# A change to a kernel

A Trainium2 kernel in raw Bass. Each change is traced through the code before it is run; then its result is given, and at the end why.

## The inputs

From the reference program:

~~~python
D_MODEL = 1024
BATCH = 1
SEQ = 256
DEPTH = 1
LRU_W = 256
LRU_BLOCKS = 4
LRU_BLOCK_W = LRU_W // LRU_BLOCKS
LRU_C = 8.0
CONV_W = 4
MLSTM_HEADS = 4
MLSTM_HEAD_DIM = 64
MLSTM_W = MLSTM_HEADS * MLSTM_HEAD_DIM
MLSTM_CHUNK = 64
SB_HEADS = 4
SB_HEAD_DIM = 64
SB_W = SB_HEADS * SB_HEAD_DIM
SB_BLOCK = 128
FF = ((8 * D_MODEL // 3 + 255) // 256) * 256
EPS = 1e-6
SPLIT_SIZES = (LRU_W, LRU_W, 2 * MLSTM_W, MLSTM_W, MLSTM_W, MLSTM_HEADS, MLSTM_HEADS,
               SB_W, SB_W, SB_W, D_MODEL, D_MODEL, D_MODEL)
IN_COLS = sum(SPLIT_SIZES)
MIX_WIDTH = D_MODEL
HEAD_DIM = 64
A_WIDTH = D_MODEL // 4
B_WIDTH = D_MODEL // 2
C_WIDTH = D_MODEL // 4
A_HEADS = A_WIDTH // HEAD_DIM
B_HEADS = B_WIDTH // HEAD_DIM
C_GROUPS = C_WIDTH // HEAD_DIM
IN_COLS_2 = 2 * A_WIDTH + 3 * B_WIDTH + 2 * C_WIDTH
CHUNK = 128
MOBA_BLOCK = 256
MOBA_TOPK = 3
Q_BLK = 64
CONV_WIDTH = 31
MEM_LEN = 256
X_HEADS = 4
X_HEAD_DIM = D_MODEL // X_HEADS
D_FF = 4 * D_MODEL
def setup_inputs(seed=0):
    out = dict(first_inputs(seed))
    for name, value in second_inputs(seed + 1).items():
        if name != "x":
            out[name + "_2"] = value
    return out
def setup_inputs(seed=0):
    import zlib
    import numpy as np
    out = dict(_drawn_inputs(seed))
    spreads = {}
    factors = {'norm_mix_g': 3.277,
     'lru_ba': 8.0,
     'lru_bx': 8.0,
     'mlstm_ig_b': 8.0,
     'norm_ffn_g': 3.388,
     'gate_ln_g_2': 3.015,
     'gate_ln_b_2': 7.552,
     'b_s_2': 5.675,
     'b_dw_2': 2.877,
     'conv_gn_b_2': 5.012}
    for name, (base, spread) in spreads.items():
        noise = np.random.default_rng([zlib.crc32(name.encode()), seed]).standard_normal(out[name].shape)
        drawn = base * np.exp(spread * noise) if base else spread * noise
        out[name] = __import__('jax').numpy.asarray(drawn.astype(out[name].dtype))
    for name, factor in factors.items():
        out[name] = (out[name] * factor).astype(out[name].dtype)
    return out
~~~

## The kernel

This version passes the check below. Parts that the changes do not touch are left out, as marked.

~~~python
from contextlib import ExitStack
import math
import concourse.bass as bass
from concourse import mybir
P = 128
T = 256
TT = T // P
D = 1024
KD = D // P
F1 = 2816
F2 = 4096
NB = 512
EPS = 1e-6
RAW = 3
SPLIT = 3
ARENA = 17466
LEAD = 2
GROUP = 2048
# ... lines 19 to 36 left out
def plan_weights(w):
    groups, chunks = [], {}
    def add(key, src, row0, kts, cols, view):
        ids = []
        per = GROUP // view
        for k in range(0, kts, per):
            nk = min(per, kts - k)
            dmas = [(src, row0 + k * P, nk, d, c, n) for d, c, n in cols]
            groups.append((dmas, view, nk, max(d + n for d, _, n in cols)))
            ids.append((len(groups) - 1, list(range(k, k + nk))))
        chunks[key] = ids
    win = w["w_in"]
    for key, cols in (("lru", [(0, 0, 512)]), ("qk", [(0, 512, 512)]), ("ifsv", [(0, 1536, 8), (8, 2056, 256)]),
                      ("vo", [(0, 1024, 512)]), ("sqk", [(0, 1544, 512)])):
        add(key, win, 0, KD, cols, NB)
    for c in range(6):
        add(("gate", c), win, 0, KD, [(0, 2312 + c * NB, NB)], NB)
    for b, name in enumerate(("w_out_lru", "w_out_mlstm", "w_out_sb")):
        add(("branch", b), w[name], 0, 2, [(0, 0, D)], D)
    for key, row in (("wo_top", 0), ("wo_bottom", 4 * P)):
        for c in range(2):
            add((key, c), w["w_o"], row, 4, [(0, c * NB, NB)], NB)
    n1 = F1 // 256
    for c in range(n1 + 1):
        if c < n1:
            add(("up1", c), w["w_ffn_in"], 0, KD, [(0, c * 256, 256), (256, F1 + c * 256, 256)], NB)
        if c >= 1:
            add(("down1", c - 1), w["w_ffn_out"], (c - 1) * 256, 2, [(0, 0, D)], D)
    def add_kv(c):
        add(("kv", c), w["w_xkv_2"], 0, KD, [(0, c * NB, NB)], NB)
    add_kv(0)
    for key, c in (("zc", 2048), ("q2", 512), ("k2", 1024), ("za", 0), ("v2", 1536)):
        add(key, w["w_in_2"], 0, KD, [(0, c, NB)], NB)
    for c in range(1, 3):
        add_kv(c)
    for key, row in (("mix_top", 0), ("mix_bottom", 4 * P)):
        for c in range(2):
            add((key, c), w["w_out_2"], row, 4, [(0, c * NB, NB)], NB)
    add_kv(3)
    for c in range(2):
        add(("xq", c), w["w_xq_2"], 0, KD, [(0, c * NB, NB)], NB)
    for c in range(2):
        add(("xo", c), w["w_xo_2"], 0, KD, [(0, c * NB, NB)], NB)
    n2 = F2 // NB
    for c in range(n2 + 1):
        if c < n2:
            add(("up2", c), w["w_ff1_2"], 0, KD, [(0, c * NB, NB)], NB)
        if c >= 1:
            add(("down2", c - 1), w["w_ff2_2"], (c - 1) * NB, 4, [(0, 0, D)], D)
    return groups, chunks
class Semaphores:
    def __init__(self, new):
# ... lines 89 to 103 left out
        self.gate_w = new("gate_w")
        self.gate_w_zero = new("gate_w_zero")
        self.gn_mean = new("gn_mean")
        self.gn_sd = new("gn_sd")
        self.gn_sq = new("gn_sq")
        self.gn_t = new("gn_t")
        self.gn_var = new("gn_var")
        self.gn_y = new("gn_y")
        self.gn_z = new("gn_z")
        self.hid_a = new("hid_a")
        self.hid_h = new("hid_h")
        self.hid_hl = new("hid_hl")
        self.hid_t = new("hid_t")
        self.ident = new("ident")
        self.if_rows = new("if_rows")
        self.if_turned = new("if_turned")
        self.ifsv_in = new("ifsv_in")
        self.kv_in = new("kv_in")
        self.lam_e = new("lam_e")
        self.ln_in = new("ln_in")
# ... lines 124 to 131 stand in the diff
        self.lru_in = new("lru_in")
        self.lru_sqrt = new("lru_sqrt")
        self.lru_t = new("lru_t")
        self.lru_tg = new("lru_tg")
        self.lru_z = new("lru_z")
        self.m_bc = new("m_bc")
        self.m_conv = new("m_conv")
        self.m_e = new("m_e")
        self.m_e_masked = new("m_e_masked")
        self.m_p = new("m_p")
        self.m_qk = new("m_qk")
        self.m_s = new("m_s")
        self.m_stab = new("m_stab")
        self.m_tanh = new("m_tanh")
        self.m_turned = new("m_turned")
        self.m_y = new("m_y")
        self.m_yb = new("m_yb")
        self.mem_in = new("mem_in")
        self.merge = new("merge")
        self.merged = new("merged")
# ... lines 152 to 186 left out
        self.w_high = new("w_high")
        self.w_used = new("w_used")
# ... lines 189 to 193 left out
        self.x_max = new("x_max")
# ... lines 195 to 214 left out
def two_blocks(nc, w, out):
    groups, chunks = plan_weights(w)
    n_groups = len(groups)
    ctx = ExitStack()
    with ctx:
# ... lines 220 to 223 left out
        raw = [sb(f"raw{s}", [P, GROUP]) for s in range(RAW)]
        high = [sb(f"high{s}", [P, GROUP], F32R) for s in range(SPLIT)]
        low = [sb(f"low{s}", [P, GROUP], F32R) for s in range(SPLIT)]
# ... lines 227 to 308 left out
        q2 = carve(4, T)
        k2 = carve(4, T)
        v2 = carve(TT, NB)
        zg = carve(TT, NB)
        vn = carve(TT, T)
        dist = carve(DIAG)
        glu = carve(2, T + DW_TAPS - 1)
        cv = carve(2, T)
        cx = carve(2 * T)
        cs = carve(2 * T)
        ln_g = carve(T)
        ln_b = carve(T)
        top[0] = attn
        post_junk = carve(TT, D)
        top[0] = attn
        x_p = carve(4, TT, T)
        x_pt = carve(4, TT, T)
        x_q = carve(KD, T)
        bank = [ctx.enter_context(nc.psum_tensor(f"bank{i}", [P, NB], F32)) for i in range(8)]
        sem = Semaphores(lambda name: ctx.enter_context(nc.semaphore(name)))
# ... lines 329 to 340 stand in the diff
        def split_of(kt, is_mem):
            if is_mem:
                return hid_h[kt // 4][:, kt % 4, :], hid_l[kt // 4][:, kt % 4, :]
            return act_h[:, kt, :], act_l[:, kt, :]
        def branch_of(b):
            return (hid1_h[b], hid1_l[b]) if b < 2 else (act_h[:, 4:6, :], act_l[:, 4:6, :])
        def hidden_of(c, first_ffn):
            return (hid1_h[c % 2], hid1_l[c % 2]) if first_ffn else (hid_h[c % 2], hid_l[c % 2])
        def col(name, i=0):
            return vec[:, VEC_OFF[name] + i:VEC_OFF[name] + i + 1]
        def f32(ap):
            return ap.bitcast(F32)
        def in2(ap):
            return ap.rearrange("p (a b) -> p a b", a=2)
        TURN_BANK = (4, 5, 6, 7), (5, 6, 7, 4)
        NORM_GAIN = ["norm_mix_g", "norm_ffn_g", "pre_mix_g_2", "mem_g_2", "pre_x_g_2", "pre_ffn_g_2"]
        X_READY_END = 4 + 4 + 2 + 3 * TT
        FINAL, POST = 6, 7
        SQRT_2_PI = math.sqrt(2 / math.pi)
        block = ctx.enter_context(nc.Block())
        class Count:
            def __init__(self):
                self.steps, self.counts, self.used, self.pairs = 0, {}, 0, 0
# ... lines 364 to 369 left out
            def pair(self, back=0):
                i = 2 * ((self.pairs - 1 - back) % 2)
                return bank[i], bank[i + 1]
            def groups_of(self, key, mode):
                for g, kts in chunks[key]:
                    yield g, kts
                    self.used += 1
                self.pairs += {"W": 2, "F": 0}.get(mode, 1)
        @block.sync
        def _(sp):
            sp.dma_start(vec_rows[0:KD, :], w["norm_mix_g"].rearrange("(r c) -> r c", c=P)).then_inc(sem.gain_in, 16)
            sp.dma_start(x[:, 1, :], w["x"][P:T, :]).then_inc(sem.x1_in, 16)
            for g, (dmas, view, nk, width) in enumerate(groups):
                if g == RAW:
                    for name, n in VEC_A[1:]:
                        sp.dma_start(vec_rows[VEC_OFF[name]:VEC_OFF[name] + n, :], w[name].rearrange("(r c) -> r c", c=P))\
                          .then_inc(sem.vec_in, 16)
                    sp.dma_start(dw_rows[0:DW_ROWS, :], w["w_dw_2"].rearrange("(r c) -> r c", c=P)).then_inc(sem.dw_in, 16)
                    for i, name in enumerate(("mlstm_ig_b", "mlstm_fg_b")):
                        sp.dma_start(if_bias[:, i:i + 1], w[name].rearrange("(a b) -> a b", b=1)).then_inc(sem.bias_in, 16)
                if g == RAW + 2:
                    sp.wait_ge(sem.gate_w_zero, 1)
                    for i, name in enumerate(("lru_wa", "lru_wx")):
                        for k in range(4):
# ... lines 394 to 400 stand in the diff
                                 src[row:row + n * P, c:c + cw].rearrange("(k p) n -> p k n", p=P))\
                      .then_inc(raw_in[g % RAW], 16)
            for t in range(TT):
                sp.wait_ge(sem.x_ready, X_READY_END - TT + 1 + t)
                sp.dma_start(out[t * P:(t + 1) * P, :], x[:, t, :]).then_inc(sem.stored, 16)
            sp.wait_ge(sem.stored, 16 * TT)
# ... lines 407 to 424 stand in the diff
                    pool.tensor_scalar(v, sums[:, t, 0:1], sums[:, t, 1:2], EPS, ALU.add, ALU.add)\
                        .then_inc(sem.pool_step, 1)
                else:
                    pool.tensor_scalar(v, sums[:, t, 0:1], EPS, None, ALU.add).then_inc(sem.pool_step, 1)
                pool.wait_ge(sem.pool_step, me.step())
                pool.tensor_tensor(rstd[:, 2 * k + t:2 * k + t + 1], v, neg_half[:, 0:1], ALU.pow)\
                    .then_inc(sem.rstd, 1)
            def setup():
                pool.memset(ident[:, :], 0.0).then_inc(sem.pool_step, 1)
                pool.wait_ge(sem.pool_step, me.step())
                pool.affine_select(out=ident[:, :], in_=ident[:, :], compare_op=ALU.not_equal, fill=1.0, base=0,
                                   pattern=[[-1, P]], channel_multiplier=1).then_inc(sem.ident, 1)
                pool.memset(neg_half[:, :], -0.5).then_inc(sem.pool_step, 1)
                pool.wait_ge(sem.pool_step, me.step())
            def constants():
                pool.memset(gate_w[0], 0.0)
                pool.memset(gate_w[1], 0.0).then_inc(sem.gate_w_zero, 1)
                pool.memset(neg_tri, -1.0).then_inc(sem.pool_step, 1)
                pool.wait_ge(sem.pool_step, me.step())
                pool.affine_select(out=neg_tri, in_=neg_tri, compare_op=ALU.is_ge, fill=0.0, base=0,
# ... lines 445 to 480 left out
                          allow_small_or_imprecise_dtypes=True).then_inc(sem.pool_step, 1)
                pool.wait_ge(sem.pool_step, me.step())
                for a in (0, 2 * P):
                    pool.affine_select(out=dist[:, a:a + P], in_=dist[:, a:a + P], compare_op=ALU.is_ge,
                                       fill=-1e30, base=0, pattern=[[-1, P]], channel_multiplier=1)\
                        .then_inc(sem.dist, 1)
            def ln_rstd():
                pool.wait_ge(sem.ln_stat, me.seen("ln_stat", 2))
                v = tiny[:, 17:20:2]
                pool.tensor_scalar(v, v, EPS, None, ALU.add).then_inc(sem.pool_step, 1)
                pool.wait_ge(sem.pool_step, me.step())
                pool.tensor_tensor(rstd[:, 24:26], v, neg_half[:, 0:2], ALU.pow).then_inc(sem.ln_rstd, 1)
            def merge_1():
                for c in range(2):
                    for t in range(TT):
                        pool.wait_ge(sem.merge, 4 + 2 * c + t + 1)
                        m = xn[:, t, c * NB:(c + 1) * NB]
                        pool.tensor_tensor(m, m, share_1[2 * c + t], ALU.add).then_inc(sem.merged_1, 1)
            def post_norm(i):
# ... lines 500 to 574 stand in the diff
            me = Count()
            split = [0]
            def f(dst, src, func, **k):
                return act.activation(dst, src, func, **k)
            def split_high(upto):
                while split[0] < min(upto, n_groups):
                    g = split[0]
                    split[0] += 1
                    act.wait_ge(raw_in[g % RAW], arrived(g))
                    if g >= SPLIT:
                        act.wait_ge(sem.w_used, g - SPLIT + 1)
                    f(part(high, g), part(raw, g), ACT.Copy).then_inc(sem.w_high, 1)
            def setup():
                act.dma_start(x[:, 0, :], w["x"][0:P, :]).then_inc(sem.x_in, 16)
            def load_row(name):
                act.dma_start(row_g[:, :], w[name].partition_broadcast(P)).then_inc(sem.row_in, 16)
            def gain_0():
                act.wait_ge(sem.gain_turned, 1)
                f(vec[:, 0:KD], bank[4][:, 0:KD], ACT.Copy).then_inc(sem.vec_out, 1)
                act.wait_ge(sem.vec_out, me.seen("vec_out"))
# ... lines 595 to 638 left out
            def norm_split(n):
                if n != 3:
                    act.wait_ge(sem.w_used, me.used)
# ... lines 642 to 651 left out
            def copy_pair(d0, d1, done, scale=1.0, func=ACT.Copy):
                act.wait_ge(sem.w_used, me.used)
# ... lines 654 to 663 left out
            def ifsv_in():
                act.wait_ge(sem.w_used, me.used)
# ... lines 666 to 668 left out
            def vo_in():
                act.wait_ge(sem.w_used, me.used)
# ... lines 671 to 673 left out
            def sqk_in():
                act.wait_ge(sem.w_used, me.used)
# ... lines 676 to 739 left out
            def high_of_branch(b):
                act.wait_ge((sem.y_a, sem.y_b, sem.y_c)[b], 1)
                if b == 2:
                    act.wait_ge(sem.w_used, me.used)
                f(flat(branch_of(b)[0]), flat(y[:, 2 * b:2 * b + 2, :]), ACT.Copy).then_inc(sem.act_h, 1)
            def turn_merged(c):
                if c == 0:
                    act.wait_ge(sem.w_used, me.used)
# ... lines 748 to 751 left out
            def hidden1(c):
                act.wait_ge(sem.w_used, me.used)
                b0, _ = me.pair()
# ... lines 755 to 757 left out
            def hidden2(c):
                act.wait_ge(sem.w_used, me.used)
# ... lines 760 to 769 left out
            def qk2_in(i):
                d = (q2, k2)[i]
# ... lines 772 to 778 left out
            def zc_in():
                act.wait_ge(sem.w_used, me.used)
# ... lines 781 to 805 left out
            def post_in(c):
                for t, b in enumerate(me.pair()):
                    if c == 1 and t == 0:
                        act.wait_ge(sem.tile0_used, me.seen("tile0_used"))
                    else:
                        act.wait_ge(sem.w_used, me.used)
                    square(b[:, :], t, c, post_junk[:, t, c * NB:(c + 1) * NB], sem.post_sum)
            def post_acc():
                for t in range(TT):
                    if t == 0:
                        act.wait_ge(sem.tile0_used, me.seen("tile0_used"))
                    else:
                        act.wait_ge(sem.w_used, me.used)
# ... lines 819 to 822 left out
            def x_exp(i):
                for h in (2 * i, 2 * i + 1):
                    act.wait_ge(sem.x_max, me.seen("x_max"))
# ... lines 826 to 834 left out
            def x_out(i):
                act.wait_ge(sem.w_used, me.used)
# ... lines 837 to 839 left out
            def ahead_of(key, mode, hold=False):
                for g, _ in me.groups_of(key, mode):
                    if not (hold and g == chunks[key][-1][0]):
                        split_high(g + LEAD + 1)
            def ahead_of_half(key, i):
                split_high(chunks[key][i][0] + LEAD + 1)
                me.used += 1
                me.pairs += i
# ... lines 848 to 853 left out
            ahead_of("lru", "C")
            copy_pair(lru_x[:, :, 3:], lru_g, sem.lru_in)
            vectors()
            ahead_of("qk", "C")
            copy_pair(m_x[:, 0:2, 3:], m_x[:, 2:4, 3:], sem.qk_in)
            ahead_of("ifsv", "T")
            ifsv_in()
            if_rows()
            ahead_of("vo", "T")
            vo_in()
            lru_gates()
            ahead_of("sqk", "C")
# ... lines 866 to 868 left out
            ahead_of(("gate", 0), "T")
            gate_in(0)
            lru_scan()
            ahead_of(("gate", 1), "T")
            gate_in(1)
            ahead_of(("gate", 2), "T")
# ... lines 875 to 877 left out
            ahead_of(("gate", 3), "T")
# ... lines 879 to 883 left out
            ahead_of(("gate", 4), "T")
# ... lines 885 to 887 left out
            ahead_of(("gate", 5), "T")
            gate_in(5)
            high_of_branch(2)
            for b in range(3):
                ahead_of(("branch", b), "W")
            for c in range(2):
                turn_merged(c)
                ahead_of(("wo_top", c), "T")
            for c in range(2):
                ahead_of(("wo_bottom", c), "T")
            norm(1)
            n1 = F1 // 256
            for c in range(n1 + 1):
                if c < n1:
                    ahead_of(("up1", c), "C")
                    hidden1(c)
                if c >= 1:
                    ahead_of(("down1", c - 1), "F")
            norm_stat(FINAL)
            norm_stat(2)
            ahead_of(("kv", 0), "C")
            norm_split(2)
            kv_in(0)
            ahead_of("zc", "C")
            zc_in()
            ahead_of("q2", "C")
            qk2_in(0)
            ahead_of("k2", "C")
            qk2_in(1)
            spatial_w_out()
            ahead_of("za", "T")
            moba_exp(0)
            ahead_of_half("v2", 0)
            za_in()
            ahead_of_half("v2", 1)
            moba_exp(1)
            copy_pair(v2[:, 0, :], v2[:, 1, :], sem.v2_in)
            ahead_of_half(("kv", 1), 0)
            moba_turned(0)
            ahead_of_half(("kv", 1), 1)
            kv_in(1)
            high_of_bank(1, bank[4], sem.mo_o)
            ahead_of(("kv", 2), "T")
# ... lines 931 to 934 left out
            ahead_of(("mix_top", 0), "T")
# ... lines 936 to 938 left out
            ahead_of(("mix_top", 1), "T")
            high_of_bank(2, bank[5], sem.mo_o)
            for c in range(2):
                ahead_of(("mix_bottom", c), "T")
                post_in(c)
            norm_stat(4)
            ahead_of(("kv", 3), "T")
            norm_split(4)
            kv_in(3)
            ahead_of(("xq", 0), "C")
            xq_in(0)
            ahead_of_half(("xq", 1), 0)
            x_exp(0)
            ahead_of_half(("xq", 1), 1)
# ... lines 953 to 958 left out
            for c in range(2):
                ahead_of(("xo", c), "T", hold=c == 1)
                post_in(c)
            norm_stat(5)
            split_high(me.used + LEAD)
            norm_split(5)
            n2 = F2 // NB
            for c in range(n2 + 1):
                if c < n2:
                    ahead_of(("up2", c), "C")
                    hidden2(c)
                if c >= 1:
                    ahead_of(("down2", c - 1), "F")
            post_acc()
        @block.vector
        def _(dve):
            me = Count()
            split = [0]
            stt, ts, tt = dve.scalar_tensor_tensor, dve.tensor_scalar, dve.tensor_tensor
            MUL, ADD, SUB, MAX, MIN = ALU.mult, ALU.add, ALU.subtract, ALU.max, ALU.min
            def split_low(upto):
# ... lines 980 to 991 stand in the diff
                dve.memset(m_v[:, :, :, 64:65], 1.0)
                dve.memset(ones4[0:4], 1.0).then_inc(sem.dve_step, 1)
                dve.wait_ge(sem.dve_step, me.step())
            def vectors():
                dve.wait_ge(sem.lam_e, me.seen("lam_e"))
                e, s_, p_, q_ = tiny[:, 2:4], tiny[:, 4:6], tiny[:, 6:8], tiny[:, 14:16]
                ts(s_, e, 2.0, None, ADD).then_inc(sem.dve_step, 1)
                dve.wait_ge(sem.dve_step, me.step())
                dve.reciprocal(s_, s_).then_inc(sem.dve_step, 1)
                dve.wait_ge(sem.dve_step, me.step())
                tt(s_, s_, e, MUL).then_inc(sem.dve_step, 1)
                dve.wait_ge(sem.dve_step, me.step())
                tt(p_, s_, s_, MUL).then_inc(sem.dve_step, 1)
                dve.wait_ge(sem.dve_step, me.step())
                ts(q_, p_, 1 / 15, None, MUL).then_inc(sem.dve_step, 1)
                dve.wait_ge(sem.dve_step, me.step())
                for k in (13, 11, 9, 7, 5, 3):
                    stt(q_, q_, 1 / k, p_, ADD, MUL).then_inc(sem.dve_step, 1)
                    dve.wait_ge(sem.dve_step, me.step())
# ... lines 1011 to 1024 left out
            def norm_split(n):
                for q in range(4):
                    dve.wait_ge(sem.act_h, me.seen("act_h"))
                    for k in range(2):
                        kt = 2 * q + k
                        h_, l_ = split_of(kt, n == 3)
                        ins = stt(l_, bank[4 + q][:, k * T:(k + 1) * T], col(NORM_GAIN[n], kt), f32(h_), MUL, SUB)
# ... lines 1032 to 1059 left out
            def if_rows():
# ... lines 1061 to 1066 left out
                stt(r[0], r[0], 0.0, r[2], MIN, SUB).then_inc(sem.dve_step, 1)
# ... lines 1068 to 1070 left out
                tt(r[1], r[1], r[3], SUB).then_inc(sem.dve_step, 1)
# ... lines 1072 to 1074 left out
                tt(r[5], r[3], r[4], ADD).then_inc(sem.m_stab, 1)
# ... lines 1076 to 1090 left out
            def mlstm_out():
                dve.wait_ge(sem.m_y, me.seen("m_y"))
                dve.wait_ge(sem.vo_in, me.seen("vo_in", 2))
                for t in range(TT):
# ... lines 1095 to 1100 left out
                    tt(den, den, cols[:, 1, t, :], MAX).then_inc(sem.dve_step, 1)
# ... lines 1102 to 1105 left out
                    tt(out_t, b[:, :, 0:64], den.unsqueeze(2).broadcast_to([P, 4, 64]), MUL).then_inc(sem.dve_step, 1)
                    dve.wait_ge(sem.dve_step, me.step())
                    stt(m_tmp[:, t, :], m_o[:, t, :], 1.0, m_tmp[:, t, :], ADD, MUL).then_inc(sem.m_yb, 1)
            def lru_scan():
# ... lines 1110 to 1116 left out
                tt(l_s, l_s, l_u, MUL).then_inc(sem.dve_step, 1)
# ... lines 1118 to 1123 left out
                tt(xa, lru_g, lru_g, MUL).then_inc(sem.dve_step, 1)
# ... lines 1125 to 1127 left out
                tt(xa, xa, lru_g, MUL).then_inc(sem.lru_gelu, 1)
# ... lines 1129 to 1136 left out
            def low_of_branch(b):
                dve.wait_ge(sem.act_h, me.seen("act_h"))
                h_, l_ = branch_of(b)
                tt(flat(l_), flat(y[:, 2 * b:2 * b + 2, :]), f32(flat(h_)), SUB).then_inc(sem.act_hl, 1)
            def merge(b):
                for c in range(2):
                    if c == 0:
                        dve.wait_ge(sem.half_used, me.seen("half_used"))
                    else:
                        dve.wait_ge(sem.w_used, me.used)
# ... lines 1147 to 1151 left out
                    if b == 2:
                        if c == 1:
                            turn_merged(0)
                        for t in range(TT):
# ... lines 1156 to 1158 left out
                            tt(m, m, share_2[2 * c + t], ADD).then_inc(sem.merged, 1)
            def low_of_bank(q, scale=1.0, b=None):
                dve.wait_ge(sem.act_h, me.seen("act_h"))
                stt(flat(act_l[:, 2 * q:2 * q + 2, :]), (b or bank[4 + q])[:, :], scale,
                    f32(flat(act_h[:, 2 * q:2 * q + 2, :])), MUL, SUB).then_inc(sem.act_hl, 1)
# ... lines 1164 to 1169 left out
            def wait_tile(t, split):
                if split and t == 0:
                    dve.wait_ge(sem.tile0_used, me.seen("tile0_used"))
                else:
                    dve.wait_ge(sem.w_used, me.used)
            def add_x(c):
                for t, b in enumerate(me.pair()):
                    wait_tile(t, c == 1)
                    o = x[:, t, c * NB:(c + 1) * NB]
                    tt(o, b[:, :], o, ADD).then_inc(sem.x_ready, 1)
            def add_acc():
                for t in range(TT):
                    wait_tile(t, True)
                    for c in range(2):
                        o = x[:, t, c * NB:(c + 1) * NB]
                        tt(o, bank[4 + 2 * t + c][:, :], o, ADD).then_inc(sem.x_ready, 1)
            def hidden1(c):
# ... lines 1187 to 1193 left out
                tt(flat(hl), h_val, f32(flat(hh)), SUB).then_inc(sem.hid_hl, 1)
                dve.wait_ge(sem.hid_hl, me.seen("hid_hl"))
            def hidden2(c):
                for b in range(2):
                    dve.wait_ge(sem.hid_t, me.seen("hid_t"))
                    tt(h_val, h_act, h_act, MUL).then_inc(sem.hid_a, 1)
                    dve.wait_ge(sem.hid_h, me.seen("hid_h"))
                    hl = flat(hid_l[c % 2][:, 2 * b:2 * b + 2, :])
                    tt(hl, h_val, f32(flat(hid_h[c % 2][:, 2 * b:2 * b + 2, :])), SUB).then_inc(sem.hid_hl, 1)
# ... lines 1203 to 1210 left out
            def ln_apply():
                dve.wait_ge(sem.ln_rstd, me.seen("ln_rstd"))
                dve.wait_ge(sem.ln_in, me.seen("ln_in", 32))
                for t in range(TT):
                    ts(vn[:, t, :], zg[:, t, T:2 * T], tiny[:, 16 + 2 * t:17 + 2 * t], rstd[:, 24 + t:25 + t],
                            SUB, MUL).then_inc(sem.dve_step, 1)
                    dve.wait_ge(sem.dve_step, me.step())
                    tt(vn[:, t, :], vn[:, t, :], ln_g, MUL).then_inc(sem.dve_step, 1)
                    dve.wait_ge(sem.dve_step, me.step())
                    tt(vn[:, t, :], vn[:, t, :], ln_b, ADD).then_inc(sem.vn, 1)
# ... lines 1221 to 1264 left out
            def group_mean():
                dve.wait_ge(sem.gn_mean, me.seen("gn_mean"))
                tt(cx, flat(cv), bank[6][:, :], SUB).then_inc(sem.dve_step, 1)
                dve.wait_ge(sem.dve_step, me.step())
                tt(cs, cx, cx, MUL).then_inc(sem.gn_sq, 1)
            def group_norm():
# ... lines 1271 to 1273 left out
                tt(cx, cx, cs, MUL).then_inc(sem.dve_step, 1)
# ... lines 1275 to 1281 left out
            def group_norm_low():
                dve.wait_ge(sem.act_h, me.seen("act_h"))
                stt(flat(act_l[:, 6:8, :]), cx, 0.5, f32(flat(act_h[:, 6:8, :])), MUL, SUB).then_inc(sem.act_hl, 1)
            def gain(b, t, c):
# ... lines 1286 to 1289 left out
                tt(xn[:, t, cut], b[:, :], row_g[:, cut], MUL).then_inc(sem.zg, 1)
# ... lines 1291 to 1301 left out
                    add_normed(i, t)
            def post_acc(i):
                for t in range(TT):
                    for c in range(2):
                        gain(bank[4 + 2 * t + c], t, c)
                    add_normed(i, t)
            def x_max(i):
                for h in (2 * i, 2 * i + 1):
                    dve.wait_ge(sem.x_s, me.seen("x_s"))
                    dve.tensor_reduce(neg_max[:, 2 * h:2 * h + 2], in2(bank[4 + h][:, :]), AX.X, MAX, negate=True)\
                        .then_inc(sem.x_max, 1)
            def x_norm(i):
                for h in (2 * i, 2 * i + 1):
                    dve.wait_ge(sem.x_p, me.seen("x_p"))
                    dve.reciprocal(soft[:, 2 * h:2 * h + 2], soft[:, 2 * h:2 * h + 2]).then_inc(sem.dve_step, 1)
                    dve.wait_ge(sem.dve_step, me.step())
                    for t in range(TT):
                        ins = ts(x_p[:, h, t, :], x_p[:, h, t, :], soft[:, 2 * h + t:2 * h + t + 1], None, MUL)
                    ins.then_inc(sem.x_n, 1)
            def ahead_of(key, mode, hold=False):
# ... lines 1322 to 1327 stand in the diff
            norm_split(0)
            ahead_of("lru", "C")
            lru_conv()
            vectors()
            ahead_of("qk", "C")
            ahead_of("ifsv", "T")
            if_rows()
            ahead_of("vo", "T")
            ahead_of("sqk", "C")
            mlstm_cols()
            mlstm_qk()
            ahead_of(("gate", 0), "T")
            lru_scan()
            mlstm_scores()
            ahead_of(("gate", 1), "T")
            mlstm_out()
            ahead_of(("gate", 2), "T")
            sb_scores()
            ahead_of(("gate", 3), "T")
            for b in range(2):
                low_of_branch(b)
            ahead_of(("gate", 4), "T")
            norm(3)
            ahead_of(("gate", 5), "T")
            low_of_branch(2)
            for b in range(3):
                ahead_of(("branch", b), "W", hold=b != 1)
                merge(b)
            ahead_of(("wo_top", 0), "T")
            turn_merged(1)
            ahead_of(("wo_top", 1), "T")
            for c in range(2):
                ahead_of(("wo_bottom", c), "T", hold=c == 1)
                add_x(c)
            norm_diag(1)
            split_low(me.used + LEAD)
            norm_split(1)
            n1 = F1 // 256
            for c in range(n1 + 1):
                if c < n1:
                    ahead_of(("up1", c), "C")
                    hidden1(c)
                if c >= 1:
                    ahead_of(("down1", c - 1), "F")
# ... lines 1372 to 1374 left out
            ahead_of(("kv", 0), "C")
            norm_split(2)
            ahead_of("zc", "C")
            zc_in()
            ahead_of("q2", "C")
            conv_dw(0, 8)
            ahead_of("k2", "C")
            conv_dw(8, 17)
            ahead_of("za", "T")
# ... lines 1384 to 1386 left out
            ahead_of("v2", "T")
# ... lines 1388 to 1391 left out
            conv_dw(24, 28)
            ahead_of(("kv", 1), "C")
            conv_dw(28, DW_TAPS)
            conv_bias()
            moba_norm(1)
            ahead_of(("kv", 2), "T")
            low_of_bank(1, b=bank[4])
            group_mean()
            spatial()
            low_of_bank(0, b=bank[7])
            group_norm()
            ahead_of(("mix_top", 0), "T")
            group_silu()
            group_norm_low()
            ahead_of(("mix_top", 1), "T")
            low_of_bank(2, b=bank[5])
            ahead_of(("mix_bottom", 0), "T")
            post_first()
            ahead_of(("mix_bottom", 1), "T")
            post_last(0)
# ... lines 1412 to 1422 stand in the diff
            ahead_of(("xo", 1), "T", hold=True)
            post_last(1)
            norm_diag(5)
            split_low(me.used + LEAD)
            norm_split(5)
            n2 = F2 // NB
            for c in range(n2 + 1):
                if c < n2:
                    ahead_of(("up2", c), "C")
                    hidden2(c)
                if c >= 1:
                    ahead_of(("down2", c - 1), "F")
            post_acc(2)
        @block.tensor
        def _(pe):
            me = Count()
            def mm(dst, lhs, rhs, start=True, stop=True, loose=True):
                return pe.matmul(dst, lhs, rhs, start=start, stop=stop, skip_group_check=loose)
            def mm3(dst, lhs_h, lhs_l, rhs_h, rhs_l, start, stop):
                mm(dst, lhs_l, rhs_h, start, False)
                mm(dst, lhs_h, rhs_l, False, False)
                return mm(dst, lhs_h, rhs_h, False, stop)
            def products(key, mode, c=0, width=NB, fresh=False, tile0=False, first=True, last=True, kt0=0, is_mem=False,
                         between=None, back_first=False):
                parity = me.pairs % 2
                ids = chunks[key]
                n_kt = sum(len(kts) for _, kts in ids)
# ... lines 1450 to 1456 stand in the diff
                    if back_first:
                        tiles = tiles[2:] + tiles[:2]
                    order = [(j, kt, t) for j, kt in tiles for t in range(TT)]
                    if by_tile:
                        order = [(j, kt, t) for t in range(TT) for j, kt in tiles]
                    for j, kt, t in order:
                        s0 = kt == 0 and first
                        s1 = kts[-1] == n_kt - 1 and kt == tiles[-1][1] and last
                        tok = slice(t * P, (t + 1) * P)
                        if fresh and t == 0 and kt % 2 == 0:
                            pe.wait_ge(sem.act_hl, me.seen("act_hl"))
                        if mode == "F":
                            in_h, in_l = (half[:, kt, :] for half in hidden_of(c, key[0] == "down1"))
                        else:
                            in_h, in_l = split_of(kt0 + kt, is_mem)
                        if mode == "T":
                            ins = mm3(bank[2 * parity + t][:, 0:width], in_h[:, tok], in_l[:, tok],
                                      wh[:, j, 0:width], wl[:, j, 0:width], s0, s1)
                        elif mode == "C":
                            for i in (2 * t, 2 * t + 1):
                                ch = slice(i * P, (i + 1) * P)
                                o = (i % 2) * T
                                ins = mm3(bank[2 * parity + i // 2][:, o:o + T], wh[:, j, ch], wl[:, j, ch],
                                          in_h, in_l, s0 and o == 0, s1)
                        else:
                            for n in range(2):
                                ins = mm3(bank[4 + 2 * t + n][:, :], in_h[:, tok], in_l[:, tok],
                                          wh[:, j, n * NB:(n + 1) * NB], wl[:, j, n * NB:(n + 1) * NB], s0, s1)
                        if by_tile and t == 0 and s1:
                            ins.then_inc(sem.tile0_used, 1)
                    ins.then_inc(sem.w_used, 1)
# ... lines 1488 to 1494 stand in the diff
                            pe.wait_ge(sem.merge, 4 * (b - 1) + 2 * n + 2)
                        elif n:
                            pe.wait_ge(sem.gate_in, 12)
                        cut = slice(n * NB, (n + 1) * NB)
                        for t in range(TT):
                            tok = slice(t * P, (t + 1) * P)
                            for kt in kts:
                                in_h, in_l = branch_of(b)
                                ins = mm3(bank[2 * ((parity + n) % 2) + t][:, :], in_h[:, kt, tok], in_l[:, kt, tok],
                                          wh[:, kt, cut], wl[:, kt, cut], kt == 0, kt == kts[-1])
                        ins.then_inc((sem.half_used, sem.w_used)[n], 1)
            def turn(dst, src):
                n = src.shape[0]
                return pe.transpose(dst, src, ident[0:n, 0:n])
            def keep_warm(n, spare=5):
                for i in range(n):
                    mm(bank[spare][:, 0:P], ident[:, :], ident[:, :])
            def gain_0():
                pe.wait_ge(sem.ident, me.seen("ident"))
# ... lines 1514 to 1622 left out
            def moba_scores(i):
                if i == 1:
                    pe.wait_ge(sem.mo_sc, me.seen("mo_sc", 4))
                for h in range(4 * i, 4 * i + 4):
# ... lines 1627 to 1630 left out
                    mm(b[:, 0:P], q2[q, h // 2, 0:P], k2[q, h // 2, 0:P])
                    mm(b[:, P:DIAG], q2[q, h // 2, P:T], k2[q, h // 2, :], start=False).then_inc(sem.mo_s, 1)
# ... lines 1633 to 1638 left out
            def moba_values(i, b):
                for h in range(4):
                    ins = weighted(b[:, (h // 2) * T:(h // 2 + 1) * T], v2, pt, 4 * i + h, h, h < 2)
# ... lines 1642 to 1682 left out
            products("lru", "C", fresh=True)
            vectors()
            products("qk", "C")
            pe.wait_ge(sem.lru_in, 2)
            products("ifsv", "T", width=264)
            if_rows()
            pe.wait_ge(sem.qk_in, 2)
            products("vo", "T")
            lru_gates()
            pe.wait_ge(sem.ifsv_in, 2)
            products("sqk", "C")
            mlstm_cols()
            pe.wait_ge(sem.vo_in, 2)
            products(("gate", 0), "T")
            mlstm_scores()
            pe.wait_ge(sem.sqk_in, 2)
            products(("gate", 1), "T")
            mlstm_out()
            pe.wait_ge(sem.gate_in, 2)
            products(("gate", 2), "T")
# ... lines 1703 to 1705 left out
            products(("gate", 3), "T")
            sb_sums()
            pe.wait_ge(sem.gate_in, 6)
            products(("gate", 4), "T")
# ... lines 1710 to 1714 left out
            products(("gate", 5), "T")
# ... lines 1716 to 1719 left out
            for c in range(2):
                turn_merged(c)
                pe.wait_ge(sem.merge, 10 + 2 * c)
                products(("wo_top", c), "T", fresh=c == 0, last=False)
            for c in range(2):
                products(("wo_bottom", c), "T", kt0=4, fresh=c == 0, tile0=c == 1, first=False)
            norm()
            n1 = F1 // 256
            for c in range(n1 + 1):
                if c < n1:
                    if c >= 2:
                        pe.wait_ge(sem.hid_a, c - 1)
                    products(("up1", c), "C", fresh=c == 0)
                if c >= 1:
                    pe.wait_ge(sem.hid_hl, c)
                    products(("down1", c - 1), "F", c - 1, tile0=c == n1, first=c == 1, last=c == n1)
            products(("kv", 0), "C", is_mem=True)
            norm()
            products("zc", "C", fresh=True)
            pe.wait_ge(sem.kv_in, 2)
            products("q2", "C")
            pe.wait_ge(sem.zc_in, 1)
            products("k2", "C")
# ... lines 1743 to 1745 left out
            products("za", "T")
            pe.wait_ge(sem.qk2_in, 4)
            moba_scores(1)
            products("v2", "T")
# ... lines 1750 to 1752 left out
            products(("kv", 1), "C", is_mem=True)
# ... lines 1754 to 1758 left out
            products(("kv", 2), "T", is_mem=True)
# ... lines 1760 to 1767 left out
            products(("mix_top", 0), "T", last=False)
# ... lines 1769 to 1771 left out
            products(("mix_top", 1), "T", last=False)
            pe.wait_ge(sem.mo_t, me.seen("mo_t", 4))
            moba_values(1, bank[5])
            for c in range(2):
                products(("mix_bottom", c), "T", kt0=4, fresh=c == 0, tile0=c == 1, first=False, back_first=c == 0)
            pe.wait_ge(sem.zg, 2)
            products(("kv", 3), "T", is_mem=True)
            norm()
            products(("xq", 0), "C", fresh=True)
            pe.wait_ge(sem.kv_in, 8)
            products(("xq", 1), "C", between=lambda: x_scores(0))
# ... lines 1783 to 1787 left out
            for c in range(2):
                products(("xo", c), "T", fresh=c == 0, tile0=c == 1)
            keep_warm(WARM[1])
            norm()
            n2 = F2 // NB
            for c in range(n2 + 1):
                if c < n2:
                    if c >= 2:
                        pe.wait_ge(sem.hid_a, F1 // 256 + 2 * (c - 1))
                    products(("up2", c), "C", fresh=c == 0)
                if c >= 1:
                    pe.wait_ge(sem.hid_hl, F1 // 256 + 2 * c)
                    products(("down2", c - 1), "F", c - 1, tile0=c == n2, first=c == 1, last=c == n2)
# ... lines 1801 to 1805 left out
_FLAT = {name for name, _ in VEC_A} | {"w_dw_2"}
# ... lines 1807 to 1824 left out
~~~

## The check

Each version is built for the chip and then run in the instruction-level simulator with its race detector on. The run must end, and the outputs must be finite and agree with the reference within bounds. A version can fail by a data race, a semaphore race, a deadlock, NaN or inf, wrong values, a read of memory that it has not written, or a refusal by the build. The simulator fills memory that was never written with NaN and refuses most reads of bytes that still belong to an earlier tile.

## Change 1, to the kernel above

~~~diff
--- before.py
+++ after.py
@@ -124,8 +124,7 @@
         self.ln_rstd = new("ln_rstd")
         self.ln_stat = new("ln_stat")
         self.log_f = new("log_f")
-        self.low_by_dve = new("low_by_dve")
-        self.low_by_pool = new("low_by_pool")
+        self.w_low = new("w_low")
         self.lru_cols = new("lru_cols")
         self.lru_conv = new("lru_conv")
         self.lru_gelu = new("lru_gelu")
@@ -329,12 +328,6 @@
         raw_in = [ctx.enter_context(nc.semaphore(f"raw_in{s}")) for s in range(RAW)]
         def arrived(g):
             return 16 * sum(len(groups[i][0]) for i in range(g % RAW, g + 1, RAW))
-        def by_pool(g):
-            return g % 2 == 1 and g != 1
-        def low_sem(g):
-            return sem.low_by_pool if by_pool(g) else sem.low_by_dve
-        def before(g):
-            return sum(by_pool(i) == by_pool(g) for i in range(g + 1))
         def part(tiles, g):
             _, view, nk, width = groups[g]
             return tiles[g % len(tiles)][:, :].rearrange("p (k n) -> p k n", n=view)[:, 0:nk, 0:width]
@@ -394,7 +387,7 @@
                             q = 64 * (k % 2)
                             sp.dma_start(gate_w[i][q:q + 64, k // 2, q:q + 64], w[name][k]).then_inc(sem.gate_w, 16)
                 if g >= RAW:
-                    sp.wait_ge(low_sem(g - RAW), before(g - RAW))
+                    sp.wait_ge(sem.w_low, g - RAW + 1)
                 tile = part(raw, g)
                 for src, row, n, d, c, cw in dmas:
                     sp.dma_start(tile[:, 0:n, d:d + cw],
@@ -407,18 +400,6 @@
         @block.gpsimd
         def _(pool):
             me = Count()
-            split = [0]
-            def split_low(upto):
-                while split[0] < min(upto, n_groups):
-                    g = split[0]
-                    split[0] += 1
-                    if not by_pool(g):
-                        continue
-                    pool.wait_ge(sem.w_high, g + 1)
-                    if g >= SPLIT:
-                        pool.wait_ge(sem.w_used, g - SPLIT + 1)
-                    pool.tensor_tensor(part(low, g), part(raw, g), f32(part(high, g)), ALU.subtract)\
-                        .then_inc(sem.low_by_pool, 1)
             def rsqrt(k, t, halves):
                 v = var[:, 2 * k + t:2 * k + t + 1]
                 if halves:
@@ -500,75 +481,23 @@
                 for t in range(TT):
                     pool.wait_ge(sem.post_sum, me.seen("post_sum", 2 if i == 2 else 3 - 2 * t))
                     rsqrt(POST + i, t, True)
-            def ahead_of(key, mode, hold=False):
-                for g, _ in me.groups_of(key, mode):
-                    if not (hold and g == chunks[key][-1][0]):
-                        split_low(g + LEAD + 1)
             setup()
             norm(0)
             constants()
-            ahead_of("lru", "C")
-            ahead_of("qk", "C")
-            ahead_of("ifsv", "T")
-            ahead_of("vo", "T")
-            ahead_of("sqk", "C")
             mlstm_cols()
-            ahead_of(("gate", 0), "T")
-            ahead_of(("gate", 1), "T")
-            ahead_of(("gate", 2), "T")
             strict(sem.sb_sp, sem.sb_masked)
-            ahead_of(("gate", 3), "T")
             strict(sem.sb_a, sem.sb_a_masked)
             norm(3)
-            ahead_of(("gate", 4), "T")
-            ahead_of(("gate", 5), "T")
-            for b in range(3):
-                ahead_of(("branch", b), "W")
-                if b == 1:
-                    merge_1()
-            for c in range(2):
-                ahead_of(("wo_top", c), "T")
-            for c in range(2):
-                ahead_of(("wo_bottom", c), "T")
+            merge_1()
             norm(1)
-            n1 = F1 // 256
-            for c in range(n1 + 1):
-                if c < n1:
-                    ahead_of(("up1", c), "C")
-                if c >= 1:
-                    ahead_of(("down1", c - 1), "F")
             norm(FINAL)
             norm(2)
-            ahead_of(("kv", 0), "C")
             block2_masks()
-            ahead_of("zc", "C")
-            ahead_of("q2", "C")
-            ahead_of("k2", "C")
-            ahead_of("za", "T")
             ln_rstd()
-            ahead_of("v2", "T")
-            ahead_of(("kv", 1), "C")
-            ahead_of(("kv", 2), "T")
-            for c in range(2):
-                ahead_of(("mix_top", c), "T")
-            for c in range(2):
-                ahead_of(("mix_bottom", c), "T")
             post_norm(0)
             norm(4)
-            ahead_of(("kv", 3), "T")
-            for c in range(2):
-                ahead_of(("xq", c), "C")
-            for c in range(2):
-                ahead_of(("xo", c), "T", hold=c == 1)
             post_norm(1)
             norm(5)
-            split_low(me.used + LEAD)
-            n2 = F2 // NB
-            for c in range(n2 + 1):
-                if c < n2:
-                    ahead_of(("up2", c), "C")
-                if c >= 1:
-                    ahead_of(("down2", c - 1), "F")
             post_norm(2)
         @block.scalar
         def _(act):
@@ -980,12 +909,10 @@
                 while split[0] < min(upto, n_groups):
                     g = split[0]
                     split[0] += 1
-                    if by_pool(g):
-                        continue
                     dve.wait_ge(sem.w_high, g + 1)
                     if g >= SPLIT:
                         dve.wait_ge(sem.w_used, g - SPLIT + 1)
-                    tt(part(low, g), part(raw, g), f32(part(high, g)), SUB).then_inc(sem.low_by_dve, 1)
+                    tt(part(low, g), part(raw, g), f32(part(high, g)), SUB).then_inc(sem.w_low, 1)
             def setup():
                 dve.memset(lru_x[:, :, 0:3], 0.0)
                 dve.memset(m_x[:, :, 0:3], 0.0)
@@ -1322,6 +1249,10 @@
                 for g, _ in me.groups_of(key, mode):
                     if not (hold and g == chunks[key][-1][0]):
                         split_low(g + LEAD + 1)
+            def ahead_of_half(key, i):
+                split_low(chunks[key][i][0] + LEAD + 1)
+                me.used += 1
+                me.pairs += i
             setup()
             norm_diag(0)
             split_low(1)
@@ -1412,11 +1343,13 @@
             norm_diag(4)
             ahead_of(("kv", 3), "T")
             norm_split(4)
-            for c in range(2):
-                ahead_of(("xq", c), "C")
-            for i in range(2):
-                x_max(i)
-                x_norm(i)
+            ahead_of(("xq", 0), "C")
+            ahead_of_half(("xq", 1), 0)
+            x_max(0)
+            x_norm(0)
+            ahead_of_half(("xq", 1), 1)
+            x_max(1)
+            x_norm(1)
             x_out()
             ahead_of(("xo", 0), "T")
             post_first()
@@ -1450,7 +1383,7 @@
                 for g, kts in me.groups_of(key, mode):
                     if between and kts[0]:
                         between()
-                    pe.wait_ge(low_sem(g), before(g))
+                    pe.wait_ge(sem.w_low, g + 1)
                     wh, wl = part(high, g), part(low, g)
                     by_tile = tile0 and kts[-1] == n_kt - 1
                     tiles = list(enumerate(kts))
@@ -1488,7 +1421,7 @@
             def branch_products(b):
                 parity = me.pairs % 2
                 for g, kts in me.groups_of(("branch", b), "W"):
-                    pe.wait_ge(low_sem(g), before(g))
+                    pe.wait_ge(sem.w_low, g + 1)
                     wh, wl = part(high, g), part(low, g)
                     for n in range(2):
                         if b:
~~~

### Trace

1. The hunks in order.
 - Semaphores: `low_by_dve` and `low_by_pool` become `w_low`.
 - `by_pool`, `low_sem` and `before` go.
 - Sync: the refill of `raw[g % 3]` waits `w_low >= g-2`.
 - GpSimd: its `split_low`, all its `ahead_of` calls and its tail split go. `merge_1` now follows `norm(3)`.
 - Vector: `split_low` handles every group into `low[g % 3]` and increments `w_low`.
 - Vector: `ahead_of_half` is added. `x_max`/`x_norm` are interleaved with the halves of `("xq", 1)`.
 - Tensor: both product routines wait `w_low >= g+1`.

2. Counting of `w_low`. Only Vector increments it, once per group in order. Group 0 gives 1 and group 89 gives 90. PE for group g waits g+1. Sync for group 3 waits 1, for group 89 waits 87. Every incrementing instruction is on one engine whose queue is strict FIFO. The removed names have no printed user left. No other engine can meet these waits.

3. Buffer reuse. Can sync overwrite `raw` while ACT still reads it? The subtraction of g follows `dve.wait_ge(sem.w_high, g + 1)`, so `w_low` implies that the high read ended. Can Vector overwrite `low[g % 3]` under PE? `dve.wait_ge(sem.w_used, g - SPLIT + 1)` means group g-3 was consumed. For g=75 that is 73, so group 72 is done. Both close. The subtraction with the same operands already ran on Vector for even groups, all SBUF and full partition start, so the added odd ones bring no PSUM operand and no different start quadrant.

4. Group numbers, needed for deadlock. Five first keys make 0-9, gates 10-21, branches 22-24, `wo_top` 25-26, `wo_bottom` 27-28. The first FFN has 11*(2+1)=33 groups, 29-61. Then kv0 62-63, zc 64-65, q2 66-67, k2 68-69, za 70-71, v2 72-73, kv1 74-75, kv2 76-77, mix_top 78-79, mix_bottom 80-81, kv3 82-83, xq0 84-85, xq1 86-87, xo0 88-89, xo1 90-91, up2 from 92. Vector formerly took even groups and group 1. The odd ones are new waits in its program.

5. Two-group phases in general. At odd g, Vector splits g+2, waiting `w_high` g+3 and `w_used` g. ACT makes that high in the same phase with no ACT work between the two iterations, and the even iteration already waited for that ACT position. The new PE demand is that the first group of the phase has ended. Does PE need, before that group, Vector work that comes after the phase call? Gate 0 (10): PE runs `mlstm_cols` first; Vector runs `mlstm_cols` and `mlstm_qk` before its call. Gate 1: PE `mlstm_scores`, Vector the same before. Gate 2: `mlstm_out` on both before. Gate 5: Vector `norm(3)` is before. zc: PE needs `act_hl` from `norm_split(2)`, also before. These close.

6. Branches. After gate 5 Vector has split up to 23. Branch 0 is held, then `merge(0)`. Branch 1 calls `split_low(26)`: groups 24 and 25. Group 25 waits `w_used` 23, which is the end of branch 0, not of branch 1; ACT makes high 25 under that same count. So `merge(1)` is reachable. After `merge(2)`, `wo_top` 0 calls `split_low(28)`: group 27 waits `w_used` 25, the end of branch 2, and `w_high` 28. ACT reaches that after `turn_merged(0)`, whose Vector part is inside `merge(2)`. Vector's `turn_merged(1)` follows, and ACT's comes after high 27. No cycle. Group 29 in `wo_bottom` 0 waits `w_used` 27, before any need for `add_x`.

7. xq1, where ACT works in halves. ACT makes high 88, then `x_exp(0)`, then high 89. `x_exp(0)` waits `x_max`. An unhalved Vector loop would wait `w_high` 90 ahead of `x_max(0)`: a cycle. The new order is `ahead_of_half(..., 0)`: `split_low(89)` ends with group 88, `w_used` 86. Then `x_max(0)`. PE runs `x_scores(0)` by `between` after group 86, before waiting `w_low` 88, which is already met. ACT passes `x_exp(0)`, makes high 89, and Vector's second half splits 89 at `w_used` 87. `me.used` rises by 2 and `me.pairs` by 0+1, the same totals as `groups_of` in mode C. It closes.

8. v2 and kv1 are halved on ACT but not on Vector. Is there the same cycle? Vector in v2 reaches 75 and waits `w_high` 76. ACT makes it after `moba_exp(0)`, high 74 and `za_in`. The old Vector already waited for high 74 there, so all that `moba_exp(0)` needs stands earlier. Only `za_in` is newly crossed; its body is left out. Vector reads `zg` for the layer norm after it, and nothing printed makes it need later Vector work. In kv1, group 77 waits `w_high` 78, after `moba_turned(0)`. That needs the Vector normalisation for index 0. Between kv1 and kv2 every Vector line is printed, with `moba_norm(1)` alone, so index 0 does not stand after the kv1 call. If PE turned only after kv1, it would need lows 74 and 75, which Vector made during v2. It closes on the printed lines.

9. Before kv2 PE may need `moba_norm(1)`; Vector has it before `ahead_of(("kv", 2), "T")`. `mix_top` 1: group 81 waits `w_used` 79, after `group_silu` and `group_norm_low`. `mix_bottom` 1: group 83 waits ACT past `post_in(0)`, which waits only `w_used`; `post_first` is earlier too. kv3: group 85 needs PE past `zg` 2, issued before. xo0: group 91 waits `w_used` 89. xo1 is held; after `post_last(1)` and `norm_diag(5)`, `split_low(94)` takes 93 at `w_used` 91, and ACT makes high 93 right after `norm_stat(5)`, before its `norm_split(5)`. No cycle.

10. FFN loops. ACT and Vector both call up, hidden, down in that order. For up2 c, PE waits `hid_a` 11+2(c-1), which Vector supplies through `hidden2(c-2)`, earlier in its program. down2 c-1 waits `hid_hl` 11+2c, met by `hidden2(c-1)`. The last trips end with `min(upto, n_groups)`.

11. GpSimd runs earlier now. `merge_1` waits `sem.merge` 5, 6, 7, 8, counts reached by `merge(1)`, so early arrival only waits. `block2_masks` writes `dist` in the shared arena: is block 1 still using it? It follows `norm(2)`, whose sums come from ACT after Vector's last block 1 addition to x, which waited for all 62 groups. That orders the old readers ahead. The mask body and the consumers' waits for other constants are partly left out; `dist` has its own semaphore. Whether hidden GpSimd helpers read `me.used` is not printed; `rsqrt`, `ln_rstd`, `merge_1` and `post_norm` do not.

12. Space does not grow and one semaphore fewer is used. Arithmetic is the same subtraction, so values hold. The riskiest change is Vector's new wait on `w_high` 90 against `x_exp(0)`; the line `ahead_of_half(("xq", 1), 0)` ahead of `x_max(0)` closes it. Second is group 75 behind `za_in`, for which no cycle shows. The forecast is that the version passes, somewhat slower.

Verdict before the run: it passes the check (chance of passing: 88 in 100).

### Result

The version passed the check. It also gave the right result on a Trainium2 chip.

## Why change 1 passed

A near version deadlocked:

~~~text
DeadlockException: Deadlock detected!
simulate(): machine quiescent with 60 timeline(s) still parked — deadlock:
  core 0 I-1116: parked on SemWait { wait: SyncWait { sync_type: semaphore, id: 204, ant_name: Some("x_max"), wait_mode: sem_ge_imm, wait_value: Some(1), wait_reg: None }, receive_overhead_ns: 8 }
  core 0 I-2189: parked on SemWait { wait: SyncWait { sync_type: semaphore, id: 197, ant_name: Some("w_high"), wait_mode: sem_ge_imm, wait_value: Some(90), wait_reg: None }, receive_overhead_ns: 11 }
[cut]
~~~

From that version to this one:

~~~diff
--- before.py
+++ after.py
@@ -1250,4 +1250,8 @@
                     if not (hold and g == chunks[key][-1][0]):
                         split_low(g + LEAD + 1)
+            def ahead_of_half(key, i):
+                split_low(chunks[key][i][0] + LEAD + 1)
+                me.used += 1
+                me.pairs += i
             setup()
             norm_diag(0)
@@ -1340,9 +1344,11 @@
             ahead_of(("kv", 3), "T")
             norm_split(4)
-            for c in range(2):
-                ahead_of(("xq", c), "C")
-            for i in range(2):
-                x_max(i)
-                x_norm(i)
+            ahead_of(("xq", 0), "C")
+            ahead_of_half(("xq", 1), 0)
+            x_max(0)
+            x_norm(0)
+            ahead_of_half(("xq", 1), 1)
+            x_max(1)
+            x_norm(1)
             x_out()
             ahead_of(("xo", 0), "T")
~~~

The change most easily breaks at `("xq", 1)`, groups 86 and 87. The scalar engine works there in halves: high parts up to group 88, then `x_exp(0)`, which waits for `x_max`, then the high part of group 89.

The near version kept the whole-phase call on the vector engine. At group 87 it runs `split_low(90)`, so group 89 waits `w_high` 90 ahead of `x_max(0)`. The message shows both sides: I-1116 parked on `x_max` at 1 and I-2189 on `w_high` at 90. These are likely `x_exp(0)` on scalar and the low split of group 89 on vector; the message names no engine. Each needs an instruction queued behind the other.

In this version `ahead_of_half(("xq", 1), 0)` stops at `split_low(89)`, which ends with group 88 and needs `w_high` 89 only. Then `x_max(0)` runs, scalar passes `x_exp(0)` and makes high 89, and the second half takes group 89.

In the kernel before the change, `by_pool(89)` was true. Vector skipped that group, and GpSimd, which has no `x_max` duty, waited instead.

The deciding rule is from code and skill page together: the ScalarE and VectorE queues are strict FIFO, so a parked wait holds all behind it.

The trace in hindsight. The forecast was right. Step 7 decided it: it named the cycle of `w_high` 90 against `x_max` and the half call that breaks it, which is the pair of waits in the near version's message. The group numbers 84-87 for `xq`, 88-91 for `xo` and 92 onward for `up2` recount correctly.

Step 8 rested partly on the left-out bodies of `za_in` and `moba_turned`, step 9 on that of `square`, and step 11 on hidden GpSimd helpers and masks. The pass settles in the simulator that group 75 behind `za_in`, group 77 behind `moba_turned(0)` and the earlier GpSimd work close no cycle and race on nothing. The chip run separately gave the right result.

To carry over. When work moves from one in-order engine to another, list each wait it brings and check that the engine meeting it does not first wait for something queued later on the receiving engine, above all where the producer does the phase in halves.
